# A change to a kernel

A Trainium2 kernel in raw Bass. Each change is traced through the code before it is run; then its result is given, and at the end why.

## The inputs

From the reference program:

~~~python
D_MODEL = 1024
BATCH = 1
SEQ = 1024
DEPTH = 1
DEC_BATCH = 8
DEC_SEQ = 4
PAST_LEN = 1024
PAGE_SIZE = 128
D_MIX = D_MODEL
MLA_HEADS = 8
QK_NOPE_DIM = 64
QK_ROPE_DIM = 32
QK_HEAD_DIM = QK_NOPE_DIM + QK_ROPE_DIM
V_HEAD_DIM = 64
Q_LORA_RANK = 256
KV_LORA_RANK = 128
MLA_WIDTH = MLA_HEADS * V_HEAD_DIM
RET_HEADS = 8
RET_DK = 64
RET_DV = 64
RET_WIDTH = RET_HEADS * RET_DV
RET_CHUNK = 128
ROPE_THETA = 10000.0
QUERY_BLOCK = 128
IN_SIZES = (Q_LORA_RANK, KV_LORA_RANK, QK_ROPE_DIM, RET_HEADS * RET_DK, RET_HEADS * RET_DK, RET_HEADS * RET_DV, RET_WIDTH)
D_IN = sum(IN_SIZES)
PEER_KEYS = 128
PEER_EXPERTS = PEER_KEYS * PEER_KEYS
PEER_HEADS = 8
PEER_QDIM = 256
PEER_TOPK = 16
PEER_BLOCK = 256
EPS = 1e-6
kernel_name = "hymba_mla_retnet_peer_step"
_drawn_inputs = setup_inputs
def setup_inputs(seed: int = 0) -> dict:
    key = jax.random.key(seed)
    ks = jax.random.split(key, 24)
    n_pages = PAST_LEN // PAGE_SIZE
    n_used = DEC_BATCH * n_pages
    n_pool = n_used + n_used // 4
    def nrm(k, shape, scale):
        return jax.random.normal(k, shape, jnp.float32) * scale
    def gain(k, shape):
        return 1.0 + 0.02 * jax.random.normal(k, shape, jnp.float32)
    page_table = jax.random.permutation(ks[0], n_pool)[:n_used].reshape(DEC_BATCH, n_pages).astype(jnp.int32)
    return {
        'x_prompt': nrm(ks[1], (BATCH, SEQ, D_MODEL), 1.0),
        'x_sample': nrm(ks[2], (DEC_BATCH, DEC_SEQ, D_MODEL), 1.0),
        'cache_kv_latent': nrm(ks[3], (DEPTH, n_pool, PAGE_SIZE, KV_LORA_RANK), 1.0),
        'cache_k_rope': nrm(ks[4], (DEPTH, n_pool, PAGE_SIZE, QK_ROPE_DIM), 1.0),
        'state_ret': nrm(ks[5], (DEPTH, DEC_BATCH, RET_HEADS, RET_DK, RET_DV), 0.5),
        'page_table': page_table,
        'attn_norm_w': gain(ks[6], (DEPTH, D_MODEL)),
        'w_in': nrm(ks[7], (DEPTH, D_MODEL, D_IN), D_MODEL ** -0.5),
        'q_a_norm_w': gain(ks[8], (DEPTH, Q_LORA_RANK)),
        'w_uq': nrm(ks[9], (DEPTH, Q_LORA_RANK, MLA_HEADS * QK_HEAD_DIM), Q_LORA_RANK ** -0.5),
        'q_norm_w': gain(ks[10], (DEPTH, QK_HEAD_DIM)),
        'kv_a_norm_w': gain(ks[11], (DEPTH, KV_LORA_RANK)),
        'w_ukv': nrm(ks[12], (DEPTH, KV_LORA_RANK, MLA_HEADS * (QK_NOPE_DIM + V_HEAD_DIM)), KV_LORA_RANK ** -0.5),
        'k_norm_w': gain(ks[13], (DEPTH, QK_HEAD_DIM)),
        'ret_norm_w': gain(ks[14], (DEPTH, RET_WIDTH)),
        'w_o': nrm(ks[15], (DEPTH, D_MIX, D_MODEL), D_MIX ** -0.5),
        'ffn_norm_w': gain(ks[16], (DEPTH, D_MODEL)),
        'w_peer_q': nrm(ks[17], (DEPTH, D_MODEL, PEER_HEADS * PEER_QDIM), D_MODEL ** -0.5),
        'peer_sub_keys1': nrm(ks[18], (DEPTH, PEER_KEYS, PEER_QDIM // 2), (PEER_QDIM // 2) ** -0.5),
        'peer_sub_keys2': nrm(ks[19], (DEPTH, PEER_KEYS, PEER_QDIM // 2), (PEER_QDIM // 2) ** -0.5),
        'peer_u': nrm(ks[20], (DEPTH, PEER_EXPERTS, D_MODEL), D_MODEL ** -0.5),
        'peer_v': nrm(ks[21], (DEPTH, PEER_EXPERTS, D_MODEL), 0.3),
    }
def setup_inputs(seed=0):
    import zlib
    import numpy as np
    out = dict(_drawn_inputs(seed))
    spreads = {}
    factors = {'q_a_norm_w': 8.0,
     'q_norm_w': 7.205,
     'k_norm_w': 8.0,
     'ret_norm_w': 3.692,
     'ffn_norm_w': 2.708}
    for name, (base, spread) in spreads.items():
        noise = np.random.default_rng([zlib.crc32(name.encode()), seed]).standard_normal(out[name].shape)
        drawn = base * np.exp(spread * noise) if base else spread * noise
        out[name] = __import__('jax').numpy.asarray(drawn.astype(out[name].dtype))
    for name, factor in factors.items():
        out[name] = (out[name] * factor).astype(out[name].dtype)
    return out
~~~

## The kernel

This version passes the check below. Parts that the changes do not touch are left out, as marked.

~~~python
from contextlib import ExitStack
import concourse.bass as bass
from concourse import mybir
ALU = mybir.AluOpType
ACT = mybir.ActivationFunctionType
F32 = mybir.dt.float32
I32 = mybir.dt.int32
U32 = mybir.dt.uint32
AX_X = mybir.AxisListType.X
P = 128
D = 1024
DC = D // P
TILES = 8
ST = 32
SEQS, STEPS = 8, 4
PAGES = 8
H = 8
NOPE, ROPE = 64, 32
QK = NOPE + ROPE
QR, KVR = 256, 128
LAT = QR + KVR + ROPE
# ... lines 22 to 28 stand in the diff
PQ_0 = O_0 + N_O
PIECES = PQ_0 + N_PQ
S_TILE = 1
B_TILES = (2, 3)
EPS = 1e-6
# ... lines 34 to 45 left out
    def wait(self, behind=0):
# ... lines 47 to 70 left out
def in_order(t):
    return S_TILE + 1 if t == TILES else t + (t > S_TILE)
# ... lines 73 to 84 left out
def hybrid_decoder_step(nc, x_prompt, x_sample, cache_latent, cache_rope, state, page_table,
# ... lines 86 to 92 left out
    with ExitStack() as ctx:
        mix_rows = nc.dram_tensor("mix_rows", (ST, D), F32).ap()
        def sb(name, shape, dt=F32):
            return ctx.enter_context(nc.sbuf_tensor(name, shape, dt))
# ... lines 97 to 100 left out
        def bank(i, n=P, w=512):
            return ps[0:n, 2 + i, 0:w]
# ... lines 103 to 120 left out
        xT = sb("xT", [P, DC, P])
        mix = sb("mix", [P, D])
        ss = sb("ss", [P, 4])
        lat = sb("lat", [P, LAT])
        latn = sb("latn", [P, QR + KVR])
        latT = sb("latT", [P, 3, P])
# ... lines 127 to 134 stand in the diff
        root_x = sb("root_x", [P, 16])
        root_y = sb("root_y", [P, 16])
        root_t = sb("root_t", [P, 16])
        ms8 = sb("ms8", [P, 16])
# ... lines 139 to 141 left out
        xn = sb("xn", [P, 2, D])
# ... lines 143 to 150 left out
        place_s = sb("place_s", [ST, P])
        spread = sb("spread", [ST, P])
# ... lines 153 to 158 left out
        kpw = gate_x[:, :, :].rearrange("p h k -> p (h k)")[:, 0:32]
        kpr = gate_x[:, :, :].rearrange("p h k -> p (h k)")[:, 32:64]
        ropet = arena[:, 1536:2048]
        kd = arena[:, 3328:3840]
# ... lines 163 to 170 stand in the diff
        scores = arena[:, 0:2048].rearrange("p (b k) -> p b k", b=2)
        probT = arena[:, 2048:4096].rearrange("p (b k) -> p b k", b=2)
        pq = arena[:, 0:512].rearrange("p (b k) -> p b k", b=2)
        sS = arena[:, 512:1024].rearrange("p (b j k) -> p b j k", b=2, j=2)
# ... lines 175 to 179 left out
        u_ring = sb("u_ring", [P, U_RING, D])
        v_ring = sb("v_ring", [P, V_RING, D])
# ... lines 182 to 215 left out
        x_s = spare_v[0:ST, 1024:2048]
# ... lines 217 to 219 left out
        cross_s = spare_k[:, 5, 192:256].rearrange("p (h b) -> p h b", h=H)
        same_s = spare_k[:, 5, 256:264]
        dec_state_s = spare_k[:, 5, 264:268]
        dec_k_s = spare_k[:, 5, 268:276]
# ... lines 224 to 250 stand in the diff
        first_in = sem("first_in")
        const_in = sem("const_in")
        const_set = sem("const_set")
        tile_in = sem("tile_in")
        w_in_buf = [sem("w_even_in"), sem("w_odd_in")]
        piece_done = sem("piece_done")
        vec = sem("vector_steps")
# ... lines 258 to 287 left out
        o_taken = sem("o_taken")
        scores_ps = sem("scores_ps")
        scores_ready = sem("scores_ready")
# ... lines 291 to 304 left out
        u_in = [sem(f"u_in_{i}") for i in range(U_RING)]
        v_in = [sem(f"v_in_{i}") for i in range(V_RING)]
# ... lines 307 to 316 left out
        y_stored = sem("y_stored")
# ... lines 318 to 324 left out
        s_pages_in = sem("s_pages_in")
# ... lines 326 to 405 left out
        def _(sp):
            def load_tile(t):
# ... lines 408 to 410 left out
                if t == TILES:
                    sp.dma_start(resid[0:ST], x_sample).then_inc(tile_in, 16)
                    sp.wait_ge(s_mix_out, 16 * 2)
                    sp.dma_start(mix[0:ST], mix_rows).then_inc(s_mix_in, 16)
# ... lines 415 to 423 left out
            def store_latents(t, latent, pe, n):
                sp.wait_ge(lat_ready, in_order(t) + 1)
                sp.dma_start(latent, latn[0:n, QR:QR + KVR]).then_inc(lat_stored, 16)
                sp.dma_start(pe, lat[0:n, QR + KVR:LAT]).then_inc(lat_stored, 16)
            def load_mask(t):
                sp.wait_ge(inner_ready, in_order(t) + 1)
                sp.dma_start(table[:, 0:(t + 1) * P], mask_rows[:, (TILES - 1 - t) * P:TILES * P]).then_inc(mask_in, 16)
            def front(t):
# ... lines 432 to 439 left out
                if t == S_TILE:
                    for w in range(O_0 - 1):
                        load_piece(TILES, w)
                    store_latents(TILES, lat_sample, pe_sample, ST)
                if t in B_TILES:
                    load_pages_tables(B_TILES.index(t))
                load_piece(t, O_0)
                if t in B_TILES:
                    sp.wait_ge(sT_ready, B_TILES.index(t) + 1)
# ... lines 449 to 452 left out
                if t not in B_TILES:
                    sp.wait_ge(scores_ready, H * (t + 1))
                    sp.dma_start(table[:], ffn_w.partition_broadcast(P)).then_inc(ffn_in, 16)
                if t == B_TILES[-1]:
                    sp.wait_ge(s_mla_taken, 1)
                    sp.dma_start(mix_rows[:, 0:512], mla_s).then_inc(s_mix_out, 16)
# ... lines 459 to 461 left out
                for w in range(PQ_0 + 2, PIECES):
                    load_piece(t, w)
                    if t + 1 in B_TILES:
                        load_pages(B_TILES.index(t + 1), w - PQ_0 - 2)
            def store_y(t):
                sp.wait_ge(y_ready, t + 1)
                if t < TILES:
                    y = y_prompt[t * P:(t + 1) * P, :].rearrange("(a q) d -> q a d", a=4)
                    sp.dma_start(y, ybuf[:]).then_inc(y_stored, 16)
                else:
                    y = y_sample.rearrange("(m c) d -> c m d", c=4)
                    for c in range(4):
                        sp.dma_start(y[c], ybuf[32 * c:32 * c + 8]).then_inc(y_stored, 16)
# ... lines 475 to 495 left out
            def load_sample(i):
                if i == 0:
                    for dst, src in ((x_s, x_sample), (rope_s[0:ST], rope_rows[TILES * P:TILES * P + ST, :]), (wkT, w_ukT),
                                     (cross_s[0:ST], s_decay_cross), (same_s[0:ST], s_same),
                                     (dec_state_s, s_decay_state), (dec_k_s[0:ST], s_decay_k),
                                     (dec_in_s[0:ST], s_decay_in), (mask4, mask_new)):
                        sp.dma_start(dst, src).then_inc(s_const_in, 16)
                else:
                    for b in range(SEQS):
                        sp.dma_start(Rs[:, i - 1, b, :], state[b, 2 * i - 2:2 * i].rearrange("h k v -> (h k) v")).then_inc(s_state_in, 16)
            def load_pages_tables(i):
                sp.wait_ge(o_taken, in_order(B_TILES[i]) + 1)
                sp.dma_start(rpages, rope_pages).then_inc(s_pages_in, 16)
                sp.wait_ge(lat_stored, 32 * (S_TILE + 2))
                for c in range(BATCH):
                    b = BATCH * i + c
                    sp.dma_start(cnew[:, c, :], lat_sample[b * STEPS:(b + 1) * STEPS, :]).then_inc(s_cnew_in, 16)
            def store_states():
                sp.wait_ge(s_R_ready, 4)
# ... lines 515 to 518 left out
                sp.dma_start(mix_rows[:, 512:1024], th[0:ST]).then_inc(s_mix_out, 16)
# ... lines 520 to 539 left out
            sp.wait_ge(y_stored, 16 * (TILES + 4))
# ... lines 541 to 545 left out
        def _(pool):
            pool.iota(iota16[:], [[1, K]], channel_multiplier=0, allow_small_or_imprecise_dtypes=True).then_inc(const_set, 1)
            pool.memset(Z[:], 0.0).then_inc(const_set, 1)
            def u_rows(t, k):
# ... lines 550 to 552 left out
                if i >= U_RING:
                    pool.wait_ge(dot_done, i - U_RING + 1)
                pool.indirect_dma_start(
                    out=u_ring[:, i % U_RING, :], out_offset=None, in_=up_rows,
                    in_offset=bass.IndirectOffsetOnAxis(ap=codes[:, t % 2, k:k + 1], axis=0),
                ).then_inc(u_in[i % U_RING], 16)
            def v_rows(t, g, j):
                v = t * SLOTS + g * GS + j
                if v >= V_RING:
                    pool.wait_ge(v_done, v - V_RING + 1)
                at = g * GS + (j if t == TILES else (j % 4) * 8 + j // 4)
                pool.indirect_dma_start(
                    out=v_ring[:, v % V_RING, :], out_offset=None, in_=down_rows,
                    in_offset=bass.IndirectOffsetOnAxis(ap=codesT[:, t % 2, at:at + 1], axis=0),
                ).then_inc(v_in[v % V_RING], 16)
# ... lines 568 to 580 left out
        def _(pe):
            def set_acc(t):
                n, place = (ST, place_s) if t == TILES else (P, place_p)
# ... lines 584 to 589 left out
            def v_round(t, g, r):
# ... lines 591 to 595 left out
                for half in range(2):
                    for c in range(4):
                        v = t * SLOTS + g * GS + 4 * r + c
                        at = (4 * r + c if t == TILES else 8 * c + r) * GS
                        if half == 0:
                            pe.wait_ge(v_in[v % V_RING], 16 * (v // V_RING + 1))
                        mm = pe.matmul(acc[32 * c:32 * c + 32, half, :], (Zs if t == TILES else Z)[:, at:at + GS],
                                       v_ring[:, v % V_RING, half * 512:(half + 1) * 512], start=False, stop=last)
                        if half == 1:
# ... lines 605 to 617 left out
            def piece(t, w, out, n, cols=PIECE):
# ... lines 619 to 621 left out
                for c in range(DC):
                    mm = pe.matmul(out, xT[:, c, 0:n], wbuf[:, PIECE_AT[t, w] % 2, c, 0:cols], start=(c == 0), stop=(c == DC - 1))
# ... lines 624 to 639 left out
            def latents(t, n):
                pe.wait_ge(lat_ready, in_order(t) + 1)
# ... lines 642 to 647 left out
            def queries(t, n):
                pe.wait_ge(latT_ready, in_order(t) + 1)
# ... lines 650 to 656 left out
            def heads_turn(t):
                pe.wait_ge(qk_ready, t + 1)
                pe.wait_ge(inner_ready, in_order(t) + 1)
# ... lines 660 to 666 left out
            def retention_turn(t, n, banks):
                for src, b in zip((rq, rk), banks):
# ... lines 669 to 671 left out
            def retention_inner(t, n):
                pe.wait_ge(rT_ready, in_order(t) + 1)
# ... lines 674 to 679 left out
            def retention_out(t, n):
                pe.wait_ge(inner_ready, in_order(t) + 1)
# ... lines 682 to 685 left out
            def qkv_and_retention(t, slots):
                queries(t, P)
                weights_landed(t, N_IN + 1)
                pe.wait_ge(rotated, in_order(t) + 1)
# ... lines 690 to 692 left out
                mm.then_inc(kv_ps if t in B_TILES else piece_done, 1)
                pe.wait_ge(rg_ready, in_order(t) + 1)
# ... lines 695 to 715 left out
            def attention(t, s):
                if s < H:
                    if s == 0:
                        pe.wait_ge(o_taken, in_order(t) + 1)
                        pe.wait_ge(qT_ready, t + 1)
                        pe.wait_ge(kT_ready, t + 1)
                    else:
                        pe.wait_ge(scores_ready, H * t + s)
                    for c in range(0, (t + 1) * P, 512):
                        e = min(c + 512, (t + 1) * P)
                        mm = pe.matmul(ps[:, 2 + c // 512, 0:e - c], qT[0:QK, s, :], kT[0:QK, s, c:e], start=True, stop=True)
# ... lines 727 to 746 left out
            def out(t, n, slots):
# ... lines 748 to 754 left out
                turn(t, 2, xn[:, t % 2], n)
                slots()
            def peer(t, s, n, slots):
# ... lines 758 to 760 left out
                for j in range(2):
                    if s < H:
                        if j == 0:
                            weights_landed(t, w)
                        for c in range(DC):
                            mm = pe.matmul(ps[:, 4 + s % 2, j * P:j * P + n], wbuf[:, PIECE_AT[t, w] % 2, c, j * P:(j + 1) * P],
                                           xT[:, c, 0:n], start=(c == 0), stop=(c == DC - 1))
# ... lines 768 to 874 left out
            def sample_mixer(slots):
# ... lines 876 to 878 left out
                pe.wait_ge(rg_ready, in_order(t) + 1)
# ... lines 880 to 906 left out
                for h in range(H):
                    pe.wait_ge(s_vexp, h + 1)
                    a = 64 * (h % 2)
                    if h == 0:
                        pe.wait_ge(inner_ready, in_order(t) + 1)
                    if h >= 2 and h % 2 == 0:
                        pe.wait_ge(s_R_ready, h // 2)
                    pe.matmul(ps[a:a + 64, 7, :], kd[0:n, h * 64:(h + 1) * 64],
                              mix_s[0:n, (h % 2) * 512:(h % 2 + 1) * 512], start=True, stop=True).then_inc(s_R_ps, 1)
                pe.wait_ge(o_taken, in_order(t) + 1)
                pe.wait_ge(s_R_ready, 4)
                slots()
            def sample_rest(slots):
                t, n = TILES, ST
# ... lines 921 to 925 left out
            def spread_sample():
                pe.wait_ge(sample_f, 1)
                pe.matmul(ps[:, 4, 0:P], spread[:], mix[0:ST, 0:P], start=True, stop=True)
                pe.matmul(ps[:, 4, P:2 * P], spread[:], gates[0:ST, 0], start=True, stop=True)
                for c in range(2):
                    mm = pe.matmul(bank(c), spread[:], xn[0:ST, 0, c * 512:(c + 1) * 512], start=True, stop=True)
# ... lines 932 to 943 left out
        def _(act):
# ... lines 945 to 964 left out
            def put_y(t):
                act.wait_ge(v_done, min((t + 1) * SLOTS, TILES * SLOTS + GS))
                if t:
                    act.wait_ge(y_stored, 16 * t)
# ... lines 969 to 978 left out
            def turned_copy(t, j, n, scale):
                act.wait_ge(turned, turn_no(t, j))
                own.wait()
                if scale is None:
                    src = bank(1).rearrange("p (c q) -> p c q", c=4)[:, :, 0:n]
                    own.raises(act.activation(xT[:, 4:8, 0:n], src, ACT.Copy), xT_b, turn_no(t, j))
                else:
                    for c in range(4):
                        ins = act.activation(xT[:, 4 + c, 0:n], bank(1, P, c * P + n)[:, c * P:], ACT.Copy, scale=scale[:, 4 + c:5 + c])
# ... lines 988 to 994 left out
            def norm_in(t, n):
                if t == TILES:
                    act.wait_ge(s_const_in, 16 * 9)
                else:
                    act.wait_ge(tile_in, 48 * (t + 1))
                    if t >= 3:
                        act.wait_ge(y_stored, 16 * (t - 2))
                own.raises(square_sum(of_s(t, x_s, resid)[0:n, :], n, D, 0), squares, square_no(t, 1))
            def lat_squares(t, n):
                act.wait_ge(piece_done, PIECE_AT[t, 1] + 1)
                if t:
                    act.wait_ge(lat_stored, 32 * in_order(t))
# ... lines 1007 to 1011 left out
            def values_and_gates(t, n):
# ... lines 1013 to 1018 left out
                own.raises(act.activation(th[0:n, :], bank(0, n), ACT.Tanh, scale=0.5), th_ready, in_order(t) + 1)
# ... lines 1020 to 1024 left out
            def qkv(t):
                own.done(q_squares(t, P))
                if t in B_TILES:
                    act.wait_ge(kv_ps, B_TILES.index(t) + 1)
                else:
                    act.wait_ge(piece_done, PIECE_AT[t, N_IN + 1] + 1)
                own.raises(act.activation(sqk, bank(3), ACT.Square), squares, square_no(t, 3))
# ... lines 1032 to 1035 left out
            def heads_turned(t):
                act.wait_ge(qT_ps, t + 1)
                if t == B_TILES[-1] + 1:
                    act.wait_ge(s_mix_out, 16 * 2)
                own.done(act.activation(qT[0:QK, 0:4, :].rearrange("p h q -> p (h q)"), bank(0, QK), ACT.Copy))
                own.raises(act.activation(qT[0:QK, 4:8, :].rearrange("p h q -> p (h q)"), bank(5, QK), ACT.Copy), qT_ready, t + 1)
            def retention(t, n, banks):
                act.wait_ge(rT_ps, in_order(t) + 1)
# ... lines 1044 to 1049 left out
                own.raises(act.activation(rkT_[:, :, 0:n], src[1], ACT.Copy, scale=0.125), rT_ready, in_order(t) + 1)
            def attention(t, s):
                if s < H:
                    act.wait_ge(scores_ready, H * t + s + 1)
# ... lines 1054 to 1056 left out
                if 1 <= s <= H:
# ... lines 1058 to 1061 left out
                    elif t >= 2:
                        act.wait_ge(y_stored, 16 * (t - 1))
# ... lines 1064 to 1120 left out
            def prompt_front(t, slots):
# ... lines 1122 to 1134 left out
                if t in B_TILES:
                    sample_batch(B_TILES.index(t), slots)
# ... lines 1137 to 1139 left out
            def pages_turned(b):
# ... lines 1141 to 1144 left out
                to = cT[b // BATCH][b % 2]
# ... lines 1146 to 1148 left out
            def key_squares(b):
                for j in range(PAGES + 1):
# ... lines 1151 to 1155 left out
                    own.raises(act.activation(sqn[m % 2][0:n, :], ps[0:n, 6 + m % 2, :], ACT.Square), kn_sq, m + 1)
# ... lines 1157 to 1162 left out
            def batch_softmax(i, slots):
# ... lines 1164 to 1170 left out
                slots()
                act.wait_ge(s_pT_ps, i + 1)
                act.wait_ge(y_stored, 16 * (B_TILES[i] - 1))
                own.raises(act.activation(pT[:, 0:512], ps[:, 6, :], ACT.Copy), s_pT_a, i + 1)
# ... lines 1175 to 1180 stand in the diff
                        pages_turned(b + 1)
                    key_squares(b)
                    slots()
                    scores_copied(b)
                batch_softmax(i, slots)
            def sample_mixer(slots):
                t, n = TILES, ST
# ... lines 1188 to 1193 left out
            def sample_rest(slots):
                t, n = TILES, ST
# ... lines 1196 to 1199 left out
                own.done(act.activation(xn[:, 0, 0:512], bank(0), ACT.Copy))
                own.raises(act.activation(xn[:, 0, 512:1024], bank(1), ACT.Copy), xn_spread, 1)
# ... lines 1202 to 1213 left out
        def _(dve):
            own = Steps(dve, vec)
            def do(instruction_of, *args, behind=0, **kwargs):
                own.wait(behind)
                own.done(instruction_of(*args, **kwargs))
            def do_signal(sem_, value, instruction_of, *args, behind=0, **kwargs):
                own.wait(behind)
                own.raises(instruction_of(*args, **kwargs), sem_, value)
            def root(n, w, at=(root_x, root_y, root_t)):
                x, y, z = (a[0:n, 0:w] for a in at)
                do(dve.tensor_scalar, y.bitcast(I32), x.bitcast(I32), 1, None, ALU.logical_shift_right)
                do(dve.tensor_scalar, y.bitcast(I32), y.bitcast(I32), -1.0, float(0x5f3759df), ALU.mult, ALU.add)
                for _ in range(3):
                    do(dve.tensor_tensor, z, y, y, ALU.mult)
                    do(dve.scalar_tensor_tensor, out=z, in0=z, scalar=-0.5, in1=x, op0=ALU.mult, op1=ALU.mult)
                    do(dve.scalar_tensor_tensor, out=y, in0=z, scalar=1.5, in1=y, op0=ALU.add, op1=ALU.mult)
# ... lines 1230 to 1236 left out
            def dot(t, k):
                i = t * SLOTS + k
                dve.wait_ge(u_in[i % U_RING], 16 * (i // U_RING + 1))
                u = u_ring[:, i % U_RING, :]
                dve.tensor_tensor_reduce(u, u, xn[:, t % 2], 1.0, 0.0, ALU.mult, ALU.add,
# ... lines 1242 to 1254 left out
            def hand_sample():
                t = TILES
                do_signal(sample_f, 1, dve.tensor_copy, mix[0:ST, 0:P], codes[0:ST, 0])
# ... lines 1258 to 1264 left out
            def turned_copy(t, j, n, scale):
                dve.wait_ge(turned, turn_no(t, j))
                src, dst = bank(0).rearrange("p (c q) -> p c q", c=4)[:, :, 0:n], xT[:, 0:4, 0:n]
# ... lines 1268 to 1271 left out
            def norm_in(t, n):
                dve.wait_ge(squares, square_no(t, 1))
                do(dve.tensor_scalar, root_x[0:n, 0:1], ss[0:n, 0:1], 1.0 / D, EPS, ALU.mult, ALU.add)
                root(n, 1)
                if t == TILES:
                    do_signal(s_x_ready, 1, dve.tensor_scalar, xn_s[0:n], x_s[0:n], root_y[0:n, 0:1], None, ALU.mult)
                else:
                    do_signal(wide_ready, wide_no(t, 0), dve.tensor_scalar, mix[0:n], resid[0:n], root_y[0:n, 0:1], None, ALU.mult)
            def rotate(dst, src, cos, sin, tmp, shape, signal=None):
                half = shape[-1] // 2
                do(dve.tensor_tensor, tmp, src, cos, ALU.mult)
                do(dve.tensor_tensor, dst[:, :, 0:half], src[:, :, half:], sin[:, :, 0:half], ALU.mult, behind=1)
                do(dve.tensor_tensor, dst[:, :, half:], src[:, :, 0:half], sin[:, :, half:], ALU.mult, behind=2)
                if signal:
                    do_signal(*signal, dve.tensor_tensor, dst, dst, tmp, ALU.add)
                else:
                    do(dve.tensor_tensor, dst, dst, tmp, ALU.add)
            def heads(ap, d=64):
                return ap.rearrange("p (h d) -> p h d", d=d)
            def half(ap, a):
                return ap.rearrange("p (r a) d -> p a r d", a=2)[:, a]
            def rotate_retention(t, n, w, b, dst, signal=None):
                dve.wait_ge(piece_done, PIECE_AT[t, w - 1] + 1)
                rows = of_s(t, rope_s, rope_t)
                rotate(heads(dst[0:n]), heads(bank(b, n)), over(rows[0:n, 64:128], 1, [n, H, 64]),
                       over(rows[0:n, 128:192], 1, [n, H, 64]), heads(ropet[0:n]), [n, H, 64], signal)
            def latents(t, n):
                dve.wait_ge(squares, square_no(t, 2))
                do(dve.tensor_scalar, root_x[0:n, 0:1], ss[0:n, 1:2], 1.0 / QR, EPS, ALU.mult, ALU.add)
                do(dve.tensor_scalar, root_x[0:n, 1:2], ss[0:n, 2:3], 1.0 / KVR, EPS, ALU.mult, ALU.add)
                root(n, 2)
                if t:
                    dve.wait_ge(lat_stored, 32 * in_order(t))
                do(dve.tensor_scalar, latn[0:n, 0:QR], lat[0:n, 0:QR], root_y[0:n, 0:1], None, ALU.mult)
                do_signal(lat_ready, in_order(t) + 1, dve.scalar_tensor_tensor, out=latn[0:n, QR:], in0=lat[0:n, QR:QR + KVR],
                          scalar=root_y[0:n, 1:2], in1=kva_wb[0:n], op0=ALU.mult, op1=ALU.mult)
            def latents_turned(t, n):
                dve.wait_ge(latT_ps, in_order(t) + 1)
                src = ps[:, 3, 0:384].rearrange("p (c q) -> p c q", c=3)
                do(dve.tensor_tensor, latT[:, 0:2, 0:n], src[:, 0:2, 0:n], over(qa_wc[:], 2, [P, 2, n]), ALU.mult)
                do_signal(latT_ready, in_order(t) + 1, dve.tensor_copy, of_s(t, latTn, latT[:, 2])[:, 0:n], src[:, 2, 0:n])
            def norm_queries(n, from_psum):
                rows = rope_s if from_psum else rope_t
                for g, b in ((0, 2), (1, 1)):
                    of = qbuf[0:n, 4 * g:4 * g + 4]
                    do(dve.tensor_tensor, of, heads(bank(b, n, 384), QK) if from_psum else of,
                       over(root_y[0:n, 4 * g:4 * g + 4], 2, [n, 4, QK]), ALU.mult, behind=g)
                do(dve.tensor_tensor, qbuf[0:n], qbuf[0:n], over(q_wb[0:n], 1, [n, H, QK]), ALU.mult)
                pe_part = heads(sqq[0:n, 0:256], ROPE)
                do(dve.tensor_copy, pe_part, qbuf[0:n, :, NOPE:])
                rotate(qbuf[0:n, :, NOPE:], pe_part, over(rows[0:n, 0:32], 1, [n, H, 32]),
                       over(rows[0:n, 32:64], 1, [n, H, 32]), heads(sqq[0:n, 256:512], ROPE), [n, H, 32])
            def rotated_key(dst, n):
                rows = rope_s if n == ST else rope_t
# ... lines 1326 to 1328 left out
            def qkv(t):
                do_signal(kd_ready, t + 1, dve.tensor_tensor, heads(kd), heads(rk[:]), over(dec_k[:], 2, [P, H, 64]), ALU.mult)
                dve.wait_ge(squares, square_no(t, 3))
                do(dve.tensor_reduce, ms8[:, 0:8], heads(sqq, QK), AX_X, ALU.add)
                do(dve.tensor_reduce, ms8[:, 8:16], heads(sqk), AX_X, ALU.add)
                do(dve.tensor_scalar, ms8[:, 8:16], ms8[:, 8:16], ss[:, 3:4], None, ALU.add)
                do(dve.tensor_scalar, root_x[:, 0:16], ms8[:], 1.0 / QK, EPS, ALU.mult, ALU.add)
# ... lines 1336 to 1345 left out
            def keys_turned(t):
                dve.wait_ge(kT_ps, t + 1)
                do(dve.tensor_copy, kT[0:QK, 0:4, t * P:(t + 1) * P], heads(bank(3, QK), P))
                do_signal(kT_ready, t + 1, dve.tensor_copy, kT[0:QK, 4:8, t * P:(t + 1) * P], heads(bank(4, QK), P))
            def group_mean(o):
                n, o3 = o.shape[0], heads(o)
                do(dve.tensor_reduce, ms8[0:n, 0:8], o3, AX_X, ALU.add)
                do(dve.tensor_scalar, ms8[0:n, 0:8], ms8[0:n, 0:8], -1.0 / 64, None, ALU.mult)
# ... lines 1354 to 1361 stand in the diff
                root(n, 8)
                do(dve.tensor_tensor, heads(o), heads(o), over(root_y[0:n, 0:8], 2, [n, H, 64]), ALU.mult)
            def group_gate(o):
                do(dve.tensor_tensor, o, o, ret_wb[:], ALU.mult)
                do(dve.tensor_tensor, o, o, th[:], ALU.mult)
            def retention_decay(t):
                dve.wait_ge(inner_ps, in_order(t) + 1)
                do(dve.tensor_tensor, half(inT, 0), heads(bank(0), P), half(dec_in, 0), ALU.mult)
                do_signal(inner_ready, in_order(t) + 1, dve.tensor_tensor, half(inT, 1), heads(bank(5), P), half(dec_in, 1), ALU.mult)
# ... lines 1371 to 1383 stand in the diff
                if s < H:
                    dve.wait_ge(scores_ps, H * t + s + 1)
                    own.wait()
                    w = (t + 1) * P
                    own.done(dve.tensor_tensor_reduce(scores[:, s % 2, 0:w], ps[:, 2:4, :].rearrange("p a b -> p (a b)")[:, 0:w], table[:, 0:w],
                       1.0, LOWEST, ALU.add, ALU.max, mx[:, s:s + 1]))
                    do_signal(scores_ready, H * t + s + 1, dve.tensor_scalar, nb[:, s:s + 1], mx[:, s:s + 1], -SCALE, None, ALU.mult)
                if 1 <= s <= H and t >= 4:
# ... lines 1392 to 1395 left out
                    else:
                        dve.wait_ge(y_stored, 16 * (t - 1))
                    do_signal(probT_a, H * (t - 4) + h + 1, dve.tensor_copy, probT[:, h % 2, 0:512], bank(2))
                if s == H + 1:
                    dve.wait_ge(pv_ps, H * (t + 1))
                    do(dve.reciprocal, sums[:], sums[:])
                    do_signal(wide_ready, wide_no(t, 1), dve.tensor_tensor, heads(mix[:, 0:512]), heads(bank(4)),
                              over(sums[:], 2, [P, H, 64]), ALU.mult)
            def out(t, n):
# ... lines 1405 to 1407 left out
                do(dve.tensor_tensor, resid[0:n, 0:512], resid[0:n, 0:512], bank(2, n), ALU.add)
                dve.wait_ge(piece_done, PIECE_AT[t, O_0 + 3] + 1)
                do_signal(h_ready, t + 1, dve.tensor_tensor, resid[0:n, 512:], resid[0:n, 512:], bank(3, n), ALU.add)
            def norm_ffn(t, n):
                dve.wait_ge(squares, square_no(t, 4))
                do(dve.tensor_scalar, root_x[0:n, 0:1], ss[0:n, 0:1], 1.0 / D, EPS, ALU.mult, ALU.add)
                root(n, 1)
                dve.wait_ge(ffn_in, 16 * min(t + 1, TILES))
                do_signal(wide_ready, wide_no(t, 2), dve.scalar_tensor_tensor, out=xn[0:n, t % 2], in0=resid[0:n],
# ... lines 1417 to 1429 left out
            def peer(t, h, n, slots):
                dve.wait_ge(keys_copied, H * t + h + 1)
                top16([(vals[0:n, j], idx8[0:n, j], sS[0:n, h % 2, j], sS2[0:n, j]) for j in range(2)])
                do_signal(keys_used, H * t + h + 1, dve.tensor_tensor, cand[0:n].rearrange("p (a b) -> p a b", a=K),
                          over(vals[0:n, 0], 2, [n, K, K]), over(vals[0:n, 1], 1, [n, K, K]), ALU.add)
# ... lines 1435 to 1442 left out
                for j in range(2):
                    do(dve.tensor_reduce, e12[0:n, j], hot[0:n, j], AX_X, ALU.add, behind=1)
                do(dve.scalar_tensor_tensor, out=codes[0:n, t % 2, h * K:(h + 1) * K], in0=e12[0:n, 0], scalar=128.0,
                   in1=e12[0:n, 1], op0=ALU.mult, op1=ALU.add)
                if t < TILES and h % 2 == 1:
                    hand_numbers(t, h // 2)
            def gate_logits(t, n):
# ... lines 1450 to 1452 left out
                do(dve.tensor_reduce, ms8[0:n, 0:8], gate_x[0:n], AX_X, ALU.add)
                do(dve.reciprocal, ms8[0:n, 0:8], ms8[0:n, 0:8])
                do(dve.tensor_tensor, gates[0:n, t % 2].rearrange("p (h k) -> p h k", h=H), gate_x[0:n],
                   over(ms8[0:n, 0:8], 2, [n, H, K]), ALU.mult)
# ... lines 1457 to 1475 left out
            def project(t, n, slots):
# ... lines 1477 to 1496 left out
                rotate_retention(t, n, 4, 3, rq)
                rotate_retention(t, n, 6, 4, rk, (rotated, in_order(t) + 1))
                dve.wait_ge(th_ready, in_order(t) + 1)
                do_signal(rg_ready, in_order(t) + 1, dve.scalar_tensor_tensor, out=th[0:n], in0=th[0:n], scalar=1.0, in1=bank(0, n),
                          op0=ALU.add, op1=ALU.mult)
            def prompt_front(t, slots):
# ... lines 1503 to 1513 left out
                for s in range(H + 2):
                    attention(t, s)
                    if 1 <= s <= 4:
                        (group_mean, group_spread, group_root, group_gate)[s - 1](oret)
# ... lines 1518 to 1520 left out
                if t in B_TILES:
                    sample_batch(B_TILES.index(t), slots)
# ... lines 1523 to 1525 left out
            def sample_queries():
                t, n = TILES, ST
                do(dve.tensor_tensor, heads(kd[0:n]), heads(rk[0:n]), over(dec_k_s[0:n], 2, [n, H, 64]), ALU.mult)
                dve.wait_ge(squares, square_no(t, 3))
                do(dve.tensor_reduce, ms8[0:n, 0:8], heads(sqq[0:n], QK), AX_X, ALU.add)
                do(dve.tensor_scalar, root_x[0:n, 0:8], ms8[0:n, 0:8], 1.0 / QK, EPS, ALU.mult, ALU.add)
                root(n, 8)
                norm_queries(n, True)
                do(dve.tensor_tensor, heads(mix_s[0:n, 0:512]), qbuf[0:n, :, 0:NOPE], over(k_wb[0:n, 0:NOPE], 1, [n, H, NOPE]), ALU.mult)
# ... lines 1535 to 1552 left out
            def sample_retention():
                t, n = TILES, ST
                dve.wait_ge(inner_ps, in_order(t) + 1)
                for g, b in ((0, 0), (1, 5)):
                    src = heads(bank(b, n), P)[:, :, 0:n]
                    dmat = half(dec_in_s[0:n].rearrange("p (h i) -> p h i", h=H), g)
                    own.wait()
                    ins = dve.tensor_tensor(half(inT_s[0:n], g)[:, :, 0:n], src, dmat, ALU.mult)
                    if g == 0:
                        own.done(ins)
                    else:
# ... lines 1564 to 1573 stand in the diff
                    do_signal(s_vexp, h + 1, dve.tensor_tensor, heads(mix_s[0:n, (h % 2) * 512:(h % 2 + 1) * 512]),
                              over(rv[0:n, h * 64:(h + 1) * 64], 1, [n, SEQS, 64]), over(same_s[0:n], 2, [n, SEQS, 64]), ALU.mult)
                    if h % 2 == 1:
                        r = h // 2
                        dve.wait_ge(s_R_ps, h + 1)
                        st = Rs[:, r].rearrange("p b v -> p (b v)")
                        do_signal(s_R_ready, r + 1, dve.scalar_tensor_tensor, out=st, in0=st, scalar=dec_state_s[:, r:r + 1],
# ... lines 1581 to 1587 stand in the diff
                do(dve.tensor_tensor, o, o, ret_wb[0:n], ALU.mult)
                do_signal(s_free, 1, dve.tensor_tensor, th[0:n], o, th[0:n], ALU.mult)
            def pages_keys(b):
                if b % 2 == 0:
                    dve.wait_ge(raw_in[b // 2], 16 * 2 * PAGES)
                if b:
                    dve.wait_ge(pageT_ps, b)
                raw, k3, tmp = (heads(a, ROPE) for a in (raw_rows[b % BATCH], kp, kpt))
                do(dve.tensor_tensor, heads(kpw8, ROPE), raw, over(k_wb[:, NOPE:], 1, [P, PAGES, ROPE]), ALU.mult)
                rotate(k3, heads(kpw8, ROPE), rpages[:, :, 0:32], rpages[:, :, 32:64], tmp, [P, PAGES, ROPE], (kp_ready, b + 1))
                do_signal(raw_taken, b + 1, dve.tensor_tensor, tmp, raw, raw, ALU.mult)
                do(dve.tensor_reduce, ss_raw[:, b % 2], tmp, AX_X, ALU.add)
            def key_sums(b):
                c = b % BATCH
                for j in range(PAGES + 1):
# ... lines 1603 to 1605 left out
                    do_signal(kn_taken, m + 1, dve.tensor_reduce, ss_k[0:n, c, j * 8:(j + 1) * 8], heads(sqn[m % 2][0:n, :]), AX_X, ALU.add)
                pages = ss_k[:, c, 0:64].rearrange("p (j h) -> p j h", j=PAGES)
                do(dve.tensor_tensor, pages, pages, over(ss_raw[:, b % 2], 2, [P, PAGES, H]), ALU.add)
            def scores_scaled(i):
                new = ss_k[0:STEPS, :, 64:72]
                do(dve.tensor_tensor, new, new, ss_new[0:STEPS, 32 * i:32 * i + 32].rearrange("p (b h) -> p b h", b=BATCH), ALU.add)
                do(dve.tensor_scalar, root_s[0][:], ss_k.rearrange("p b c -> p (b c)"), 1.0 / QK, EPS, ALU.mult, ALU.add)
# ... lines 1613 to 1620 left out
            def batch_softmax(i, slots):
                slots()
                dve.wait_ge(s_ps, i + 1)
                do(dve.tensor_reduce, smx[:, 0:1], ps[:, 6:8, :].rearrange("p a b -> p (a b)"), AX_X, ALU.max)
                do(dve.tensor_tensor, s4, ps[:, 5, 304:304 + STEPS], mask4, ALU.add)
                do(dve.tensor_reduce, smx[:, 1:2], s4, AX_X, ALU.max)
# ... lines 1627 to 1630 left out
                dve.wait_ge(y_stored, 16 * (B_TILES[i] - 1))
                do(dve.tensor_copy, pT[:, 512:1024], ps[:, 7, :])
                do_signal(s_pT_b, i + 1, dve.tensor_copy, pT[0:STEPS, 1024:1152], ps[0:STEPS, 5, 0:P])
                dve.wait_ge(s_prob, i + 1)
                do(dve.tensor_tensor, smx[:, 6:7], smx[:, 4:5], smx[:, 5:6], ALU.add)
# ... lines 1636 to 1642 left out
            def sample_batch(i, slots):
                t = B_TILES[i]
                first, end = BATCH * i, BATCH * (i + 1)
                dve.wait_ge(y_stored, 16 * (t - 1))
# ... lines 1647 to 1665 left out
                if i == 1:
                    dve.wait_ge(piece_done, PIECE_AT[t, N_IN + 1] + 1)
                    do_signal(s_mla_taken, 1, dve.tensor_copy, mla_s, bank(0, ST))
            def sample_mixer(slots):
                t, n = TILES, ST
# ... lines 1671 to 1677 left out
            def sample_rest(slots):
                t, n = TILES, ST
# ... lines 1680 to 1696 left out
def shape_constants():
    import numpy as np
    f = np.float32
    def rope(pos, width):
        half = width // 2
        inv = (f(10000.0) ** (-np.arange(half, dtype=f) / f(half))).astype(f)
# ... lines 1703 to 1719 left out
    s = (np.arange(ST) % STEPS).astype(f)
    seq = np.arange(ST) // STEPS
    same = (seq[:, None] == np.arange(SEQS)[None, :]).astype(f)
    within = inner(STEPS)
    s_in = np.zeros((ST, H, ST), f)
# ... lines 1725 to 1727 left out
    out = dict(
# ... lines 1729 to 1731 left out
        s_decay_in=s_in.reshape(ST, H * ST), s_decay_cross=np.exp(lg[None, :, None] * (s[:, None, None] + 1)) * same[:, None, :],
# ... lines 1733 to 1735 left out
        place_new=np.array([[float(i // 32 == n % 4 and i % 32 == n // 4) for i in range(P)] for n in range(ST)]),
        spread_new=np.tile(np.eye(ST), (1, 4)),
    )
    return {k: np.ascontiguousarray(v, dtype=f) for k, v in out.items()}
def kernel(x_prompt, x_sample, cache_kv_latent, cache_k_rope, state_ret, page_table, attn_norm_w, w_in,
# ... lines 1741 to 1759 left out
    ins = dict(
        x_prompt=np.asarray(x_prompt)[0], x_sample=np.asarray(x_sample).reshape(ST, D),
# ... lines 1762 to 1772 left out
    outs = dict(y_prompt=(TILES * P, D), y_sample=(ST, D), lat_prompt=(TILES * P, KVR), pe_prompt=(TILES * P, ROPE),
                R_prompt=(H, 64, 64), lat_sample=(ST, KVR), pe_sample=(ST, ROPE), R_sample=(SEQS, H, 64, 64))
# ... lines 1775 to 1787 left out
~~~

## The check

Each version is built for the chip and then run in the instruction-level simulator with its race detector on. The run must end, and the outputs must be finite and agree with the reference within bounds. A version can fail by a data race, a semaphore race, a deadlock, NaN or inf, wrong values, a read of memory that it has not written, or a refusal by the build. The simulator fills memory that was never written with NaN and refuses most reads of bytes that still belong to an earlier tile.

## Change 1, to the kernel above

~~~diff
--- before.py
+++ after.py
@@ -22,7 +22,7 @@
 K = 16
 SLOTS = H * K
 GROUPS, GS = 4, 32
-U_RING, V_RING = 7, 9
+U_RING, V_RING = 8, 9
 PIECE = 256
 N_IN, N_LAT, N_O, N_PQ = 10, 2, 4, 8
 O_0 = N_IN + N_LAT
@@ -127,8 +127,8 @@
         kT = sb("kT", [P, H, D])
         vN = sb("vN", [P, TILES, 512])
         qT = sb("qT", [P, H, P])
-        rq = sb("rq", [P, 512])
-        rk = sb("rk", [P, 512])
+        rq = qT[:, 0:4, :].rearrange("p h q -> p (h q)")
+        rk = qT[:, 4:8, :].rearrange("p h q -> p (h q)")
         rv = sb("rv", [P, 512])
         th = sb("th", [P, 512])
         R = sb("R", [P, 4, 64])
@@ -163,8 +163,7 @@
         sqk = xT[:, :, :].rearrange("p c q -> p (c q)")[:, 0:512]
         inT = xT
         inT_s = arena[:, 0:1024].rearrange("p (h i) -> p h i", h=H)
-        crossv = rq[:, :]
-        osq = rk[:, :]
+        osq = sqk
         oret = mix[:, 512:1024]
         rqT = mix[:, 0:512].rearrange("p (r q) -> p r q", r=4)
         rkT = mix[:, 512:1024].rearrange("p (r q) -> p r q", r=4)
@@ -224,27 +223,30 @@
         dec_in_s = spare_k[:, 6, 0:256]
         xn_s = xn[:, S_TILE % 2]
         qp4 = xn[:, S_TILE % 2]
-        mix_s = qT[:, :, :].rearrange("p h q -> p (h q)")
+        mix_s = xT[:, :, :].rearrange("p c q -> p (c q)")
+        crossv_s = x_s[:, 0:512]
+        osq_s = x_s[:, 512:1024]
+        qflat = qT[:, :, :].rearrange("p h q -> p (h q)")
         oret_s = h_cur[:, 0:512]
         rqT_s = h_cur[:, 512:640].rearrange("p (r t) -> p r t", r=4)
         rkT_s = h_cur[:, 640:768].rearrange("p (r t) -> p r t", r=4)
         qnT = h_cur[:, 768:896].rearrange("p (r t) -> p r t", r=4)
         raw_rows = [spare_v[:, 1024 + 256 * c:1280 + 256 * c] for c in range(BATCH)]
-        cT = [[mix_s, xn[:, t % 2]] for t in B_TILES]
+        cT = [[qflat, xn[:, t % 2]] for t in B_TILES]
         kpT = rv[:, :].rearrange("p (b c) -> p b c", b=2)
         kp, kpt = th[:, 0:256], th[:, 256:512]
         rpages = xT[:, 0:4].rearrange("p c q -> p (c q)").rearrange("p (j c) -> p j c", j=PAGES)
         cnew = xT[0:STEPS, 4:8]
         QPT = h_cur[:, :].rearrange("p (q b h s) -> p q b h s", q=4, b=SEQS, h=H)
-        sqn = [rq, rk]
         ol = latT[:, 0]
         sT = arena[:, 0:1152].rearrange("p (j b c) -> p j b c", j=PAGES + 1, b=BATCH)
         prob = arena[:, 1152:2180]
         pT = arena[:, 2304:3456]
+        sqn = [pT[:, 0:512], pT[:, 512:1024]]
         ss_k = arena[:, 3456:3744].rearrange("p (b c) -> p b c", b=BATCH)
         kpw8 = arena[:, 3744:4000]
         root_s = (table[:, 0:288], table[:, 288:576], table[:, 576:864])
-        mla_s = mix_s[0:ST, 0:512]
+        mla_s = qflat[0:ST, 0:512]
         Zs = kT[:, 0]
         def page(b, j):
             return spare_k[:, 2 * (b % BATCH) + j // 4, (j % 4) * KVR:(j % 4 + 1) * KVR]
@@ -1175,6 +1177,7 @@
                 slots()
             def sample_batch(i, slots):
                 first, end = BATCH * i, BATCH * (i + 1)
+                act.wait_ge(y_stored, 16 * (B_TILES[i] - 1))
                 pages_turned(first)
                 for b in range(first, end):
                     if b + 1 < end:
@@ -1354,8 +1357,9 @@
                 do(dve.tensor_tensor, o3, o3, over(ms8[0:n, 0:8], 2, [n, H, 64]), ALU.add)
             def group_spread(o):
                 n = o.shape[0]
-                do(dve.tensor_tensor, osq[0:n], o, o, ALU.mult)
-                do(dve.tensor_reduce, ms8[0:n, 0:8], heads(osq[0:n]), AX_X, ALU.add)
+                sq = osq if n == P else osq_s
+                do(dve.tensor_tensor, sq, o, o, ALU.mult)
+                do(dve.tensor_reduce, ms8[0:n, 0:8], heads(sq), AX_X, ALU.add)
             def group_root(o):
                 n = o.shape[0]
                 do(dve.tensor_scalar, root_x[0:n, 0:8], ms8[0:n, 0:8], 1.0 / 64, EPS, ALU.mult, ALU.add)
@@ -1371,13 +1375,13 @@
             def retention_state(t):
                 dve.wait_ge(cross_ps, t + 1)
                 for a in range(2):
-                    do(dve.tensor_tensor, half(heads(crossv), a), heads(bank(2 + a, P, 256)),
+                    do(dve.tensor_tensor, half(heads(oret), a), heads(bank(2 + a, P, 256)),
                        over(dec_cross[:].rearrange("p (r a) -> p a r", a=2)[:, a], 2, [P, 4, 64]), ALU.mult)
                 do(dve.tensor_tensor, R[:], R[:], over(dec_state[:], 2, [P, 4, 64]), ALU.mult)
                 do_signal(R_ready, t + 2, dve.tensor_tensor, R[:], R[:], heads(bank(4, P, 256)), ALU.add)
             def retention_sum(t):
                 dve.wait_ge(o_ps, in_order(t) + 1)
-                do_signal(o_taken, in_order(t) + 1, dve.tensor_tensor, oret, bank(1), crossv, ALU.add)
+                do_signal(o_taken, in_order(t) + 1, dve.tensor_tensor, oret, bank(1), oret, ALU.add)
             def attention(t, s):
                 if s == 0:
                     dve.wait_ge(mask_in, 16 * (t + 1))
@@ -1564,10 +1568,10 @@
                         own.raises(ins, inner_ready, in_order(t) + 1)
                 for h in range(H):
                     dve.wait_ge(s_cross_ps, h + 1)
-                    own_part = heads(osq[0:n])
+                    own_part = heads(osq_s)
                     do_signal(s_cross_taken, h + 1, dve.tensor_tensor, own_part, heads(bank(2 + h % 2, n)),
                               over(cross_s[0:n, h], 2, [n, SEQS, 64]), ALU.mult)
-                    do(dve.tensor_reduce, crossv[0:n, h * 64:(h + 1) * 64], own_part.rearrange("p b v -> p v b"), AX_X, ALU.add)
+                    do(dve.tensor_reduce, crossv_s[:, h * 64:(h + 1) * 64], own_part.rearrange("p b v -> p v b"), AX_X, ALU.add)
                 for h in range(H):
                     if h >= 2:
                         dve.wait_ge(s_R_ps, h - 1)
@@ -1581,7 +1585,7 @@
                                   in1=bank(5), op0=ALU.mult, op1=ALU.add)
                 dve.wait_ge(o_ps, in_order(t) + 1)
                 o = oret_s[0:n]
-                do_signal(o_taken, in_order(t) + 1, dve.tensor_tensor, o, bank(1, n), crossv[0:n], ALU.add)
+                do_signal(o_taken, in_order(t) + 1, dve.tensor_tensor, o, bank(1, n), crossv_s, ALU.add)
                 group_mean(o)
                 group_spread(o)
                 group_root(o)
~~~

### Trace

1. Hunks in order.
   - `U_RING` goes 7 to 8, affecting `u_ring`, `u_in` and the `dot_done` thresholds.
   - `rq` and `rk` become the two halves of `qT`.
   - `crossv` is dropped. `osq` becomes `sqk`, the first 512 columns of `xT`.
   - `mix_s` moves from `qT` to `xT`. `crossv_s` and `osq_s` are the halves of `x_s` in `spare_v`. `qflat` names `qT` for `cT` and `mla_s`.
   - `sqn` moves from `rq`/`rk` to `pT[:, 0:1024]`, arena columns 2304 to 3328.
   - ACT `sample_batch` gains a `y_stored` wait.
   - `group_spread` chooses `osq` or `osq_s`.
   - `retention_state` writes its cross term into `oret`, and `retention_sum` adds in place.
   - Sample retention uses `osq_s` and `crossv_s`.

2. Space. `u_ring` grows by D * 4 = 4096 bytes a partition. Removing `rq` and `rk` returns 2 * 512 * 4 = 4096 bytes. The net is zero, so no space refusal follows.

3. The ring. For i = 0 to 7 there is no reuse wait. At i = 8, `pool.wait_ge(dot_done, i - U_RING + 1)` asks for 1, the dot of i = 0, which used slot 0. The gather raises `u_in[0]` to 32, and DVE waits `16 * (8 // 8 + 1)` = 32. At i = 1023 the slot is 7 and both sides compute from the same constant. One semaphore per slot is kept, as the Trainium skill's DMA page asks. This closes.

4. `rq` and `rk` on `qT` within a prompt tile. Can ACT's `heads_turned` overwrite `rk` before DVE has read it for `kd`? ACT does `act.wait_ge(qT_ps, t + 1)`. PE's `heads_turn` first does `pe.wait_ge(qk_ready, t + 1)`, and `kd_ready` is raised at the top of DVE's `qkv(t)`, ahead of the normalised queries. PE's turns of `rq` and `rk` feed `rT_ready`, then the inner product and `inner_ready`, on which `heads_turn` also waits. This closes through `qk_ready` and `inner_ready`.

5. `oret` as the cross term. `oret` and `rkT` are both `mix[:, 512:1024]`. The inner product reads `rkT`; `retention_state` writes after `cross_ps`. The order of inner and cross on PE lies in omitted lines (674 to 715), so this cannot be completely closed. If inner comes first, the Trainium skill's TensorE page says matmuls complete in program order, and `cross_ps` would cover it. The in-place add in `retention_sum` reads and writes identical elements from one DVE instruction, with one PSUM input, which is legal.

6. `osq` on `xT`. The prompt path calls `group_spread(oret)` at s = 2 of the attention loop: `(group_mean, group_spread, group_root, group_gate)[s - 1](oret)`. For n == P it now writes `sqk`, columns 0 to 511 of `xT`, on all 128 partitions, then reads them with `tensor_reduce`. The earlier tenant is `inT = xT`, read by PE's `retention_out`. `retention_sum` waits `o_ps` before the loop begins, so the old reads are done. That side closes.

7. Who else writes those columns after `o_taken`? The printed line is `rpages = xT[:, 0:4].rearrange("p c q -> p (c q)")`, 4 * 128 = 512 columns: exactly the bytes of `sqk`. The writer is SP's `load_pages_tables`:
   `sp.wait_ge(o_taken, in_order(B_TILES[i]) + 1)` and then `sp.dma_start(rpages, rope_pages).then_inc(s_pages_in, 16)`.
   For t = 2, `in_order(2)` = 2 + 1 = 3, so the wait is for 4. DVE raises 4 in `retention_sum(2)`. The DMA may start as soon as that lands.

8. Following tile 2 on DVE: `retention_sum(2)` raises `o_taken` to 4; PE's attention waits on the same value before its first scores; DVE runs `attention(2, 0)`, `attention(2, 1)`, `group_mean`, `attention(2, 2)`, then `group_spread`, which writes and reads `xT[:, 0:512]`. The visible waits along this path are `mask_in`, `scores_ps`, and for the products the DVE step semaphore. None counts `s_pages_in`. In the other direction, SP's DMA waits on `o_taken`, which is raised before `group_spread`, so the DMA is not behind the DVE accesses either.

9. Could another SP wait earlier in `front(2)` order the DMA after s = 2? The printed `scores_ready` wait is under `if t not in B_TILES` and comes later than `load_pages_tables`. Lines 432 to 439 are left out; the function's own guard is `o_taken`, and no hunk adds a wait to SP. Could DVE wait for the DMA before the loop? Lines 1503 to 1513 are left out, and no hunk adds one. The old `osq` was `rk`, private to this period, so `o_taken` was then enough; the new tenant starts after that signal. The same pair recurs at t = 3 with `o_taken` 5. It is an unordered write against write and write against read. If the DMA lands first, `pages_keys` later multiplies by squares of `oret` in place of the rope table, so the fault also damages values.

10. `mla_s` is still at `qT`: `qflat[0:ST, 0:512]`, now the same bytes as `rq[0:32]`. SP copies it out with `sp.dma_start(mix_rows[:, 0:512], mla_s).then_inc(s_mix_out, 16)` during front 3. The printed protection is ACT's `if t == B_TILES[-1] + 1: act.wait_ge(s_mix_out, 16 * 2)` in `heads_turned(4)`. DVE's `rotate_retention(4, P, 4, 3, rq)` now writes these bytes earlier, in `project`, with a printed wait only on `piece_done`. Lines 1477 to 1496 are omitted; on the printed text this may be a second unordered pair, a DMA read against a DVE write.

11. `sqn` in the arena. Columns 2304 to 3328 overlap `probT`, arena 2048 to 4096, and are clear of `kd` at 3328. ACT writes `sqn` after PE's key products and after the added `y_stored` wait. `pT` is written over it only after `s_pT_ps`, which follows scores that need the reduced key sums. The main chain is ordered.

12. Sample operands. `x_s` is read by `norm_in` before the retention products overwrite it, and the residual is loaded again by `sp.dma_start(resid[0:ST], x_sample)`. `raw_rows` reuses the same `spare_v` columns; the waits of `load_pages` are left out. `mix_s` in `xT` must follow the last sample piece reading `xT`; those PE and DVE lines are partly left out. `crossv_s` is filled head by head, 64 columns each for h = 0 to 7, before `o_taken` reads it. Partition starts are all 0, so the operands are legal.

13. Weighing. The forecast is a race between SP's `rpages` load and DVE's `group_spread` on `xT[:, 0:512]` in tile 2, ordered by nothing printed. It is met before the `mla_s` / `rq` pair of tiles 3 and 4. The detector should report it before corrupted values reach the output comparison.

Verdict before the run: it fails with a data race (chance of passing: 4 in 100).

### Result

The version failed with a data race.

~~~text
RaceCondition: Single-core race (core 0)
WRITE(xT) without proper synchronization with prior op WRITE(xT) that updates s_pages_in to 16, but this WRITE only waited on s_pages_in >= 0. The prior op is SDMA packets on HWDGE queue of SP (qSPDynamicHW) engines 0,1,2,3,4,5,6,7,8,9,10,11,12,13,14,15 (#248 on engine 0).
Prior Instruction I-1220 :  SP DMACopy wait:S[o_taken]>=4 out=[dt.float32@xT_set:[[1024, 128], [1, 512]]] in=[dt.float32@rope_pages_set:[[512, 128], [1, 512]]] queue=qSPDynamicHW mode=Copy oob_is_err=True cce_op=AluOpType.bypass single_packet=False ant_dge_precooked=True  update:S[s_pages_in]+=16
Current Instruction I-23644 : DVE TensorTensor wait:S[scores_ready]>=19 out=[dt.float32@xT_set:[[1024, 128], [1, 512]]] in=[dt.float32@mix_set+512:[[1024, 128], [1, 512]], dt.float32@mix_set+512:[[1024, 128], [1, 512]]] op=AluOpType.mult  update:S[vector_steps]++1
~~~

## Trying a fix

Steps 7 to 9 found this fault. I-1220 is SP's `rpages` load, let go by `o_taken` 4; I-23644 is DVE's square into `sqk`, waiting only on `scores_ready` 19, with `s_pages_in` uncounted. Scratch outside `xT` must replace `osq = sqk`. Step 10's `mla_s` pair needs `s_mix_out` counted before `rq`.

~~~diff
--- before.py
+++ after.py
@@ -164,5 +164,5 @@
         inT = xT
         inT_s = arena[:, 0:1024].rearrange("p (h i) -> p h i", h=H)
-        osq = sqk
+        osq = mix[:, 0:512]
         oret = mix[:, 512:1024]
         rqT = mix[:, 0:512].rearrange("p (r q) -> p r q", r=4)
@@ -1499,4 +1499,6 @@
                     gate_logits(t - 1, P)
                 slots()
+                if t == B_TILES[-1] + 1:
+                    dve.wait_ge(s_mix_out, 16 * 2)
                 rotate_retention(t, n, 4, 3, rq)
                 rotate_retention(t, n, 6, 4, rk, (rotated, in_order(t) + 1))
~~~

The squares move to the half of `mix` that held `rqT`. DVE has waited `cross_ps` and `o_ps` by then, and itself writes the attention result there only at s = 9. SP issues both `s_mix_out` stores by front 3, so the wait for 32 should not deadlock. Space is unchanged. The risk is a hidden fault in left-out guards: `load_pages` against `crossv_s`, or `sqn` in the arena. Chance of passing: 72 in 100.

The patched version passed the check.

The run bears out that squares in `mix[:, 0:512]` end the race, keeping `rpages` on `o_taken`; it was not made on a chip. The extra `s_mix_out` wait was never tested alone. "needs `s_mix_out` counted" is unproven: it guesses at left-out lines 1477 to 1496, and the wait may add more order than needed. "must replace" is too strong: holding the load until the squares were reduced should also end this race.

## Why change 1 failed

The message and the code show the fault: `o_taken` 4, on which the load waits, is raised by `retention_sum(2)` before `group_spread` writes and reads `sqk`, and the square counts nothing of `s_pages_in`. A DMA's wait keeps it off memory still in use only if what it counts is ordered after the end of that use. The Trainium skill's architecture page states that engines run in parallel and synchronize only through semaphores. Before change 1 `osq` was `rk`, a separate buffer, so the early `o_taken` was enough for `rpages`. A chip could be harmed: the load may be overwritten before `pages_keys` uses it, or may land between the square and its reduction (not run).

The trace in hindsight. Steps 7 and 8 decided it. Step 10 calls its pair unordered only "on the printed text", and whether it was a fault is not settled: the message does not name it, lines 1477 to 1496 are left out, and the patched version adds a wait for it, so its pass does not tell whether the pair was ordered before. Step 8 leaves the square's wait to "the DVE step semaphore", while the message shows it waiting on `scores_ready`; the conclusion stands. Steps 5, 11 and 12 lean partly on left-out lines, and the passing run settles their doubts for the check only. The recounted values hold: net zero space, 1 and 32 at i = 8, and `o_taken` 4 and 5.

To carry over. When a scratch buffer is moved onto memory that a DMA loads later, check that what the DMA waits for comes after the last use by the new tenant, not only by the old one.
